# A change to a kernel

A Trainium2 kernel in raw Bass. Each change is traced through the code before it is run; then its result is given, and at the end why.

## The inputs

From the reference program:

~~~python
D_MODEL = 1024
BATCH = 1
SEQ = 256
DEPTH = 2
CTX_LEN = 256
GRID_W = 64
N_DIR = 2
N_BRANCH = 3
BRANCH_WIDTH = 512
RMS_EPS = 1e-6
NEG_INF = -1e30
RWKV_HEAD = 64
RWKV_HEADS = BRANCH_WIDTH // RWKV_HEAD
RWKV_DECAY_LORA = 64
RWKV_A_LORA = 64
RWKV_V_LORA = 32
RWKV_G_LORA = 128
RWKV_LNX_EPS = 64e-5
NA_HEAD = 64
NA_HEADS = BRANCH_WIDTH // NA_HEAD
NA_WIN_R = 8
NA_WIN_C = 16
NA_QC = 16
NA_BAND = NA_QC + NA_WIN_C
NA_NCB = GRID_W // NA_QC
MLSTM_HEADS = 4
MLSTM_DQK = 64
MLSTM_DV = BRANCH_WIDTH // MLSTM_HEADS
MLSTM_CHUNK = 64
GATE_CAP = 15.0
ROPE_ROT = MLSTM_DQK // 4
ROPE_BASE = 10000.0
N_EXPERTS = 64
TOP_K = 8
N_GROUPS = 8
TOPK_GROUPS = 4
D_EXPERT = 128
D_SHARED = 256
ROUTED_SCALE = 2.5
RWKV_COLS = 3 * BRANCH_WIDTH + N_DIR * RWKV_DECAY_LORA + N_DIR * RWKV_A_LORA + RWKV_G_LORA
NA_COLS = 3 * BRANCH_WIDTH
MLSTM_QK = MLSTM_HEADS * MLSTM_DQK
MLSTM_COLS = 2 * MLSTM_QK + 2 * BRANCH_WIDTH + 2 * N_DIR * MLSTM_HEADS
GATE_COLS = N_BRANCH * D_MODEL
~~~

The reference program's inputs, by name, type and shape:

~~~text
x: float32 [1, 256, 1024]
c: float32 [1, 1024]
ctx: float32 [1, 256, 1024]
c_ctx: float32 [1024]
w_ada: float32 [2, 1024, 6144]
b_ada: float32 [2, 6144]
norm1_g: float32 [2, 1024]
norm2_g: float32 [2, 1024]
w_in: float32 [2, 1024, 8080]
rw_mu: float32 [2, 1920]
rw_w0: float32 [2, 2, 512]
rw_w2: float32 [2, 2, 64, 512]
rw_a0: float32 [2, 2, 512]
rw_a2: float32 [2, 2, 64, 512]
rw_k_k: float32 [2, 512]
rw_k_a: float32 [2, 512]
rw_r_k: float32 [2, 8, 64]
rw_g2: float32 [2, 128, 512]
rw_lnx_g: float32 [2, 512]
rw_lnx_b: float32 [2, 512]
rw_v0: float32 [1, 512]
rw_v1: float32 [1, 512, 32]
rw_v2: float32 [1, 32, 512]
na_qn_g: float32 [2, 64]
na_kn_g: float32 [2, 64]
na_rpb: float32 [2, 8, 15, 31]
ml_i_bias: float32 [2, 2, 4]
ml_f_bias: float32 [2, 2, 4]
ml_norm_g: float32 [2, 512]
w_branch: float32 [2, 3, 512, 1024]
w_out: float32 [2, 1024, 1024]
moe_router: float32 [2, 1024, 64]
moe_bias: float32 [2, 64]
moe_w_gate: float32 [2, 64, 1024, 128]
moe_w_up: float32 [2, 64, 1024, 128]
moe_w_down: float32 [2, 64, 128, 1024]
sh_w_gate: float32 [2, 1024, 256]
sh_w_up: float32 [2, 1024, 256]
sh_w_down: float32 [2, 256, 1024]
~~~

## The kernel

This version passes the check below. Parts that the changes do not touch are left out, as marked.

~~~python
from contextlib import ExitStack
import numpy as np
import concourse.bass as bass
from concourse import mybir
F32 = mybir.dt.float32
U32 = mybir.dt.uint32
ALU = mybir.AluOpType
ACT = mybir.ActivationFunctionType
AX = mybir.AxisListType
P = 128
D = 1024
KD = D // P
SEQ = 256
CTX = 256
T = CTX + SEQ
DEPTH = 2
C = 512
KC = C // P
# ... lines 19 to 23 left out
ML_HEADS = 4
# ... lines 25 to 45 left out
R_T, K_T, V_T, WD_T, AD_T, GD_T, GATE_T = 0, 4, 8, 12, 13, 14, 15
NQ_T, NK_T, MQ_T, MK_T, MO_T = 0, 4, 8, 10, 12
PAR = {}
def _par_layout():
    at = 0
# ... lines 51 to 59 left out
    at = 0
# ... lines 61 to 69 left out
def constants():
    c = np.zeros((P, NCST), np.float32)
    def put(name, a):
        at, n = CST[name]
# ... lines 74 to 111 left out
    key, query = np.arange(P)[:, None], np.arange(P)[None, :]
# ... lines 113 to 117 left out
class Signal:
    def __init__(self, sem, base=0):
        self.sem = sem
        self.base = base
    def at(self, n):
        return self.base + n
    def advance(self, n):
        self.base += n
class Kit:
    def __init__(self, nc):
        self.nc, self.free, self.used, self.count = nc, [], [], 0
    def signals(self, *names, fresh=False):
        out = []
        for n in names:
            self.count += 1
            if fresh or not self.free:
                s = Signal(self.nc.alloc_semaphore(f"{n}_{self.count}"))
            else:
                s = self.free.pop(0)
            if not fresh:
                self.used.append(s)
            out.append(s)
        return out
# ... lines 141 to 143 left out
    def cst(self, name, rows=P):
        at, n = CST[name]
        return self.cst_sb[0:rows, at:at + n]
    def par(self, l, name, rows=P):
        at, n = PAR[name]
        return self.par_sb[0:rows, l * NPAR + at:l * NPAR + at + n]
# ... lines 150 to 154 left out
    at, g = {2: (1, "n1"), 3: (1, "n1"), 8: (4, "n2"), 9: (4, "n2")}[b]
# ... lines 156 to 182 left out
def stage_start(nc, k, x, h, pr):
# ... lines 184 to 189 left out
    with ExitStack() as ctx:
# ... lines 191 to 194 left out
        sg = ctx.enter_context(nc.sbuf_tensor("cv_sig", [P, KD, 2], F32))
# ... lines 196 to 201 left out
        with nc.Block(no_gpsimd_drain=True) as block:
            @block.sync
            def _(sp):
                sp.dma_start(cv[:], k.d_c).then_inc(cst_in.sem, 16)
                sp.dma_start(k.cst_sb[:], k.d_cst).then_inc(cst_in.sem, 16)
                sp.dma_start(k.par_sb[:], k.d_par).then_inc(cst_in.sem, 16)
                for i in range(2):
                    sp.dma_start(x[:, 4 * i:4 * i + 4], k.d_xin[:, 4 * i:4 * i + 4]).then_inc(x_in[i].sem, 16)
                for j in range(ADA_FIRST):
                    sp.dma_start(blocks[j], k.d_ada[0, j].rearrange("p (k n) -> p k n", k=KD)).then_inc(ada_in[j].sem, 16)
                load_projection(sp, k, 0, 0)
                load_projection(sp, k, 0, 1)
            @block.scalar
            def _(act):
                act.wait_ge(cst_in.sem, cst_in.at(48))
                act.activation(sg[:], cv[:], ACT.Sigmoid).then_inc(silu.sem, 1)
                for c in range(KD):
                    act.wait_ge(x_in[c // 4].sem, x_in[c // 4].at(16))
                    act.activation(tmp[:, c], x[:, c], ACT.Square).then_inc(sq_done.sem, 1)
                act.wait_ge(sum_done.sem, sum_done.at(1))
                act.activation(rstd[:], psS[:], ACT.Sqrt, scale=1.0 / D, bias=k.cst("eps")[:, 0:1]).then_inc(root_done.sem, 1)
                for j in range(ADA_FIRST):
                    act.wait_ge(block_done.sem, block_done.at(j + 1))
                    if j >= 2:
                        act.wait_ge(turned.sem, turned.at(j - 1))
                    act.activation(row[:, j % 2], ps[:, j % 2, 0:P], ACT.Copy).then_inc(row_out.sem, 1)
                act.wait_ge(scaled.sem, scaled.at(KD))
                act.wait_ge(ready.sem, ready.at(1))
                for c in range(KD):
                    act.activation(h[:, c, 0:CTX], tmp[:, c, 0:CTX], ACT.Identity, scale=k.mod[:, 0, 0, KD + c:KD + c + 1],
                                   bias=k.mod[:, 0, 0, c:c + 1])
            @block.tensor
            def _(pe):
                pe.wait_ge(cst_in.sem, cst_in.at(48))
                for c in range(KD):
                    pe.wait_ge(sq_done.sem, sq_done.at(c + 1))
# ... lines 238 to 255 left out
            def _(dve):
                dve.memset(ps[:], 0.0).then_inc(zeroed.sem, 1)
                dve.wait_ge(silu.sem, silu.at(1))
                dve.tensor_tensor(k.silu[:], sg[:], cv[:], ALU.mult).then_inc(silu.sem, 1)
                dve.wait_ge(root_done.sem, root_done.at(1))
                dve.reciprocal(rstd[:], rstd[:])
                dve.drain()
                for c in range(KD):
                    dve.tensor_tensor(tmp[:, c], x[:, c], rstd[:], ALU.mult).then_inc(scaled.sem, 1)
# ... lines 265 to 272 left out
                dve.memset(k.scratch[:, 0:1], 0.0).then_inc(ready.sem, 1)
# ... lines 274 to 282 left out
def stage_norm(nc, k, l, which, x, h, t0, x_home=None):
    sq_done, sum_done, root_done, scaled, h_done, x_saved = k.signals(
        "norm_sq", "norm_sum", "norm_root", "norm_scaled", "norm_h", "norm_x_saved")
    N = T - t0
    shift, scale = (0, 1) if which == 1 else (3, 4)
    with ExitStack() as ctx:
# ... lines 289 to 291 left out
        with nc.Block(no_gpsimd_drain=True) as block:
            if x_home is not None:
                @block.sync
                def _(sp):
                    load_projection(sp, k, l, 0)
                    load_projection(sp, k, l, 1)
                    sp.dma_start(x_home, x[:]).then_inc(x_saved.sem, 16)
                    sp.wait_ge(x_saved.sem, x_saved.at(16))
            @block.scalar
            def _(act):
                for c in range(KD):
                    act.activation(tmp[:, c, t0:T], x[:, c, t0:T], ACT.Square).then_inc(sq_done.sem, 1)
                act.wait_ge(sum_done.sem, sum_done.at(1))
                act.activation(rstd[:, t0:T], ps[:, 0:N], ACT.Sqrt, scale=1.0 / D, bias=k.cst("eps")[:, 0:1]
                               ).then_inc(root_done.sem, 1)
                for c in range(KD):
                    act.wait_ge(scaled.sem, scaled.at(c + 1))
                    for s in range(2):
                        if s * CTX >= t0:
                            last = act.activation(h[:, c, s * CTX:(s + 1) * CTX], tmp[:, c, s * CTX:(s + 1) * CTX],
                                                  ACT.Identity,
                                                  scale=k.mod[:, l, s, scale * KD + c:scale * KD + c + 1],
                                                  bias=k.mod[:, l, s, shift * KD + c:shift * KD + c + 1])
                    last.then_inc(h_done.sem, 1)
            @block.vector
            def _(dve):
                dve.wait_ge(root_done.sem, root_done.at(1))
                dve.reciprocal(rstd[:, t0:T], rstd[:, t0:T])
                dve.drain()
                for c in range(KD):
                    dve.tensor_tensor(tmp[:, c, t0:T], x[:, c, t0:T], rstd[:, t0:T], ALU.mult).then_inc(scaled.sem, 1)
            @block.tensor
            def _(pe):
                for c in range(KD):
                    pe.wait_ge(sq_done.sem, sq_done.at(c + 1))
                    last = pe.matmul(ps[:, 0:N], k.cst("ones"), tmp[:, c, t0:T], start=c == 0, stop=c == KD - 1)
                last.then_inc(sum_done.sem, 1)
# ... lines 329 to 332 left out
def stage_projection(nc, k, l, h, pr, pn, vna, vml):
# ... lines 334 to 336 left out
    late = {R_T + c for c in range(KC)} | {GD_T} | {16 + t for t in (*range(NQ_T, NQ_T + 4), MQ_T, MQ_T + 1, *range(MO_T, MO_T + 4))}
# ... lines 338 to 343 left out
    with ExitStack() as ctx:
# ... lines 345 to 352 left out
        with nc.Block(no_gpsimd_drain=True) as block:
            @block.sync
            def _(sp):
                def load_ada(a):
                    if a < NA:
                        if a >= 3:
                            sp.wait_ge(ada_summed.sem, ada_summed.at(a - 2))
                        sp.dma_start(aring[:, a % 3], k.d_ada[ada[a][0], ada[a][1]].rearrange("p (k n) -> p k n", k=KD)
                                     ).then_inc(ada_in[a % 3].sem, 16)
                sp.dma_start(k.d_h, h[:]).then_inc(h_saved.sem, 16)
                load_ada(0)
                load_ada(1)
                for j in range(2, NBLK):
                    load_ada(2 * j - 2)
                    sp.wait_ge(tile_done.sem, tile_done.at(4 * (j - 1)))
                    load_projection(sp, k, l, j)
                    load_ada(2 * j - 1)
                for a in range(2 * NBLK - 2, NA):
                    load_ada(a)
                sp.wait_ge(h_saved.sem, h_saved.at(16))
# ... lines 373 to 415 left out
            def _(act):
                def row_out(a):
                    act.wait_ge(ada_done.sem, ada_done.at(a + 1))
                    if a >= 2:
                        act.wait_ge(ada_turned.sem, ada_turned.at(a - 1))
                    act.activation(row[:, a % 2], psA[:, 0:P], ACT.Copy).then_inc(ada_out.sem, 1)
                for n in range(4 * NBLK):
                    act.wait_ge(tile_done.sem, tile_done.at(n + 1))
                    if n < 36:
                        dst = (pr if n < 16 else pn if n < 32 else vna)[:, n % (16 if n < 32 else 4), first(n):T]
                        act.activation(dst, ps[:, n % NB, first(n):T], ACT.Copy).then_inc(tile_out.sem, 1)
                    else:
                        act.activation(vml[:, n % 4, :, 0:P], ps[:, n % NB].rearrange("p (h v) -> p h v", h=ML_HEADS),
                                       ACT.Copy).then_inc(tile_out.sem, 1)
                    if NA and n % 2 and n > 1:
                        row_out(n // 2 - 1)
                if NA:
                    row_out(NA - 1)
            @block.vector
            def _(dve):
# ... lines 436 to 458 left out
                def finish(a):
# ... lines 460 to 466 left out
                    dve.memset(k.scratch[:, 0:1], 0.0).then_inc(ada_mod.sem, 1)
# ... lines 468 to 478 left out
def stage_attention(nc, k, l, pn, vna):
    qt0 = 0 if l == 0 else 2
    NP = HEADS // 2
# ... lines 482 to 490 left out
    with ExitStack() as ctx:
        def sb(name, shape):
            return ctx.enter_context(nc.sbuf_tensor(f"na_{name}{l}", shape, F32))
# ... lines 494 to 496 left out
        rk = sb("rk", [P, NP, T])
# ... lines 498 to 510 left out
        with nc.Block(no_gpsimd_drain=True) as block:
            @block.sync
            def _(sp):
                sp.dma_start(bias[:], k.d_nab[l].rearrange("p (h q n) -> p h q n", h=HEADS, q=2)
                             ).then_inc(bias_in.sem, 16)
            @block.scalar
            def _(act):
                for i in range(NP):
                    act.activation(ksq[:, i], pn[:, NK_T + i], ACT.Square).then_inc(sq_done.sem, 1)
                for i in range(NP):
                    act.wait_ge(ksum_ps.sem, ksum_ps.at(i + 1))
                    act.activation(rk[:, i], psS[:, i], ACT.Ln, scale=1.0 / HD, bias=k.cst("eps")[:, 0:1]
                                   ).then_inc(logged.sem, 1)
                act.wait_ge(qsum_ps.sem, qsum_ps.at(1))
                act.activation(rq[:, qt0:4], psQ[:, qt0:4], ACT.Ln, scale=1.0 / HD, bias=k.cst("eps")[:, 0:1]
                               ).then_inc(logged.sem, 1)
                for i in range(NP):
                    act.wait_ge(logged.sem, logged.at(i + 1))
                    act.activation(rk[:, i], rk[:, i], ACT.Exp, scale=-0.5).then_inc(rk_done.sem, 1)
                act.wait_ge(logged.sem, logged.at(NP + 1))
# ... lines 531 to 558 left out
            def _(dve):
# ... lines 560 to 566 left out
                for i in range(NP):
                    dve.wait_ge(rk_done.sem, rk_done.at(i + 1))
                    dve.scalar_tensor_tensor(out=pn[:, NK_T + i], in0=pn[:, NK_T + i], scalar=gain[:, 1:2],
                                             in1=rk[:, i], op0=ALU.mult, op1=ALU.mult).then_inc(normed.sem, 1)
# ... lines 571 to 588 left out
                def scaled(v):
# ... lines 590 to 603 left out
            def _(pe):
                for i in range(NP):
                    pe.wait_ge(sq_done.sem, sq_done.at(i + 1))
                    pe.matmul(psS[:, i], k.cst("blk"), ksq[:, i], start=True, stop=True).then_inc(ksum_ps.sem, 1)
# ... lines 608 to 658 left out
        for sg, n in zip((bias_in, sq_done, qsq_done, ksum_ps, qsum_ps, logged, rk_done, rq_done, normed, s_ps, s_out,
                          max_done, exp_done, t_done, pt_out, o_ps, o_scaled, o_turned, o_out),
                         (16, NP, NP, NP, 1, NP + 1, NP, 1, NP, NU, NU, NU, NU, 2 * NU, 2 * NU, 2 * NU, NU, NU, NU)):
            sg.advance(n)
def stage_mlstm(nc, k, l, pr, pn, vml, h1):
# ... lines 664 to 674 left out
    with ExitStack() as ctx:
        def sb(name, shape):
            return ctx.enter_context(nc.sbuf_tensor(f"ml_{name}{l}", shape, F32))
        def pp(name, shape):
            return ctx.enter_context(nc.psum_tensor(f"ml_{name}{l}", shape, F32))
# ... lines 680 to 696 left out
        sq = sb("sq", [P, ML_HEADS, 4, P])
# ... lines 698 to 702 left out
        psB = pp("psB", [P, 512])
# ... lines 704 to 724 left out
        with nc.Block(no_gpsimd_drain=True) as block:
            @block.sync
            def _(sp):
                for u in range(AHEAD_SLOTS):
                    load_gate(sp, k, l, u)
                sp.dma_start(mc[:], k.d_mlc).then_inc(cst_in.sem, 16)
                for u in range(AHEAD_SLOTS, AHEAD[l]):
                    load_gate(sp, k, l, u)
                sp.wait_ge(k.ahead_out.sem, k.ahead_out.at(HEAD + MID))
                sp.dma_start(k.d_gates[:, 0:HEAD + MID, c0:T], k.gates[:, 0:HEAD + MID]).then_inc(saved.sem, 16)
                sp.wait_ge(saved.sem, saved.at(16))
                sp.wait_ge(k.ahead_out.sem, k.ahead_out.at(NF))
                sp.dma_start(k.d_gates[:, HEAD + MID:NF, c0:T], k.gates[:, HEAD + MID:NF]).then_inc(saved.sem, 16)
                sp.wait_ge(saved.sem, saved.at(32))
            @block.gpsimd
            def _(pool):
                for d in range(2):
                    pool.memset(w[:, d], 0.0)
                pool.memset(vml[:, :, :, P:MV], 1.0).then_inc(zeroed.sem, 1)
            @block.scalar
            def _(act):
# ... lines 746 to 769 left out
                for u, (h, d) in enumerate(units):
# ... lines 771 to 783 left out
                    act.activation(bs[:, d, c0:T], psB[:, c0:T], ACT.Copy).then_inc(bs_done.sem, 1)
# ... lines 785 to 808 left out
            def _(dve):
# ... lines 810 to 833 left out
                dve.tensor_scalar(gc[:], g[:, 0:CTX], F[:, CTX - 1:CTX], None, ALU.add).then_inc(b_done.sem, 1)
# ... lines 835 to 895 left out
            def _(pe):
                for i in range(4):
                    if i >= 2:
                        pe.wait_ge(rot_done.sem, rot_done.at(i - 1))
                    pe.matmul(psT[:, i % 2, 0:SEQ], k.cst("perm"), pn[:, MQ_T + i, CTX:T],
# ... lines 901 to 915 left out
                def spread(u):
# ... lines 917 to 919 left out
                    pe.matmul(psB[:, c0:T], sel[:, d * 4 + h], b[:, c0:T], start=True, stop=True).then_inc(bb_done.sem, 1)
                def scores(h):
# ... lines 922 to 928 left out
                    for i in range(2):
                        last = pe.matmul(psA[:, 2, i * SEQ:(i + 1) * SEQ],
                                         pn[r:r + HD, kt, CTX + i * P:CTX + (i + 1) * P], pn[r:r + HD, qt, CTX:T],
# ... lines 932 to 963 left out
        for sg, n in zip((cap_in, tanh_done, sig_done, log_done, b_done, gt_ps, gt_done, rot_ps, rot_done, cst_in, zeroed,
# ... lines 965 to 967 left out
            sg.advance(n)
        for j, signal in enumerate(k.ahead_in):
            signal.advance(16 * len(range(j, AHEAD[l], AHEAD_SLOTS)))
        k.ahead_done.advance(AHEAD[l])
        k.ahead_out.advance(AHEAD[l])
def stage_rwkv_features(nc, k, l, pr, sg, aa, kk, ka, g):
    (w_in, mix_done, sum_done, own_done, shifted, act_done, lora_done, lora_out, vf_moved, kk_raw,
     ksq_done, ksum_done, kclamped, klogged, kroot_done, kk_done, ka_done) = k.signals(
        "rw_w_in", "rw_mix", "rw_shift_sum", "rw_shift_own", "rw_shifted", "rw_lora_in", "rw_lora", "rw_lora_out",
        "rw_vf", "rw_kk_raw", "rw_ksq", "rw_ksum", "rw_kclamped", "rw_klog", "rw_kroot", "rw_kk", "rw_ka")
    late = l == DEPTH - 1
    NS = 3
    order = [WD_T, AD_T, GD_T, *range(K_T, K_T + KC), *range(V_T, V_T + KC), *range(R_T, R_T + KC)]
# ... lines 981 to 983 left out
    def first(t):
        return CTX if late and (t == GD_T or R_T <= t < R_T + KC) else 0
# ... lines 986 to 990 left out
    with ExitStack() as ctx:
        def sb(name, shape):
            return ctx.enter_context(nc.sbuf_tensor(f"rf_{name}{l}", shape, F32))
# ... lines 994 to 998 left out
        sq = sb("sq", [P, KC, T])
# ... lines 1000 to 1008 left out
        with nc.Block(no_gpsimd_drain=True) as block:
            @block.sync
            def _(sp):
                sp.dma_start(lw[:], k.d_lora[l]).then_inc(w_in.sem, 16)
                if l:
                    sp.dma_start(vf[:], k.d_vf).then_inc(vf_moved.sem, 16)
                else:
                    sp.wait_ge(shifted.sem, shifted.at(VS + KC))
                    sp.dma_start(k.d_vf, pr[:, V_T:V_T + KC]).then_inc(vf_moved.sem, 16)
                    sp.wait_ge(vf_moved.sem, vf_moved.at(16))
            @block.scalar
            def _(act):
# ... lines 1021 to 1025 left out
                def job(n):
                    kind, d, c = jobs[n]
                    act.wait_ge(lora_done.sem, lora_done.at(n + 1))
                    if kind == "w":
                        last = act.activation(sg[:, d, c], ps[:, n % 4], ACT.Sigmoid,
                                              bias=k.par(l, "w0")[:, d * KC + c:d * KC + c + 1])
                    elif kind == "a":
                        last = act.activation(aa[:, d, c], ps[:, n % 4], ACT.Sigmoid,
                                              bias=k.par(l, "a0")[:, d * KC + c:d * KC + c + 1])
# ... lines 1035 to 1038 left out
                    else:
                        last = act.activation(vs[:, c], ps[:, n % 4], ACT.Sigmoid, bias=k.par(l, "v0")[:, c:c + 1])
# ... lines 1041 to 1055 left out
                for c in range(KC):
                    act.wait_ge(kclamped.sem, kclamped.at(c + 1))
                    act.activation(sq[:, c], sq[:, c], ACT.Ln).then_inc(klogged.sem, 1)
                for c in range(KC):
                    act.wait_ge(klogged.sem, klogged.at(c + 1))
                    act.activation(sq[:, c], sq[:, c], ACT.Exp, scale=-0.5).then_inc(kroot_done.sem, 1)
            @block.gpsimd
            def _(pool):
                for c in range(KC):
                    pool.wait_ge(shifted.sem, shifted.at(KS + c + 1))
                    pool.tensor_scalar(ka[:, c], pr[:, K_T + c], k.par(l, "ka")[:, c:c + 1], None, ALU.mult)
                    pool.wait_ge(kk_raw.sem, kk_raw.at(c + 1))
                    pool.tensor_scalar(pr[:, K_T + c], pr[:, K_T + c], oka[:, c:c + 1], None, ALU.mult
                                       ).then_inc(ka_done.sem, 1)
            @block.vector
            def _(dve):
                mu = k.par(l, "mu")
                dve.tensor_scalar(m1[:], mu, -1.0, 1.0, ALU.mult, ALU.add)
                dve.tensor_scalar(oka[:], k.par(l, "ka"), -1.0, 1.0, ALU.mult, ALU.add)
# ... lines 1075 to 1087 left out
                def raw(c):
                    dve.tensor_scalar(kk[:, c], pr[:, K_T + c], k.par(l, "kk")[:, c:c + 1], None, ALU.mult
                                      ).then_inc(kk_raw.sem, 1)
                def square(c):
                    dve.tensor_tensor(sq[:, c], kk[:, c], kk[:, c], ALU.mult).then_inc(ksq_done.sem, 1)
                def clamp(c):
                    dve.wait_ge(ksum_done.sem, ksum_done.at(c + 1))
                    dve.tensor_scalar(sq[:, c], psK[:, c], 1e-24, None, ALU.max).then_inc(kclamped.sem, 1)
# ... lines 1096 to 1116 left out
                if l:
                    dve.wait_ge(vf_moved.sem, vf_moved.at(16))
                    for c in range(KC):
                        dve.tensor_tensor(vf[:, c], vf[:, c], pr[:, V_T + c], ALU.subtract)
# ... lines 1121 to 1125 left out
                    for c in range(KC):
                        dve.tensor_tensor(pr[:, V_T + c], pr[:, V_T + c], vf[:, c], ALU.add)
                for c in range(KC):
                    dve.wait_ge(kroot_done.sem, kroot_done.at(c + 1))
                    dve.tensor_tensor(kk[:, c], kk[:, c], sq[:, c], ALU.mult).then_inc(kk_done.sem, 1)
                dve.wait_ge(ka_done.sem, ka_done.at(KC))
            @block.tensor
            def _(pe):
                pe.wait_ge(w_in.sem, w_in.at(16))
                pe.wait_ge(act_done.sem, act_done.at(2))
                for n, (kind, d, c) in enumerate(jobs):
                    if n == 8:
                        for i in range(KC):
                            pe.wait_ge(ksq_done.sem, ksq_done.at(i + 1))
                            pe.matmul(psK[:, i], k.cst("blk"), sq[:, i], start=True, stop=True).then_inc(ksum_done.sem, 1)
# ... lines 1141 to 1150 left out
                    elif kind == "v1":
                        pe.wait_ge(shifted.sem, shifted.at(VS + KC))
                        for i in range(KC):
                            last = pe.matmul(ps[0:32, n % 4], v1[:, i], pr[:, V_T + i], start=i == 0, stop=i == KC - 1)
# ... lines 1155 to 1158 left out
                    last.then_inc(lora_done.sem, 1)
        for x, n in zip((w_in, mix_done, sum_done, own_done, shifted, act_done, lora_done, lora_out, vf_moved, kk_raw,
                         ksq_done, ksum_done, kclamped, klogged, kroot_done, kk_done, ka_done),
                        (16, 1, NT, NT, NT, 2, len(jobs), len(jobs), 16, KC, KC, KC, KC, KC, KC, KC, KC)):
            x.advance(n)
def stage_rwkv_scan(nc, k, l, pr, pn, sg, aa, kk, ka, y):
    names = ("gates", "exps", "feats", "mats", "turned", "masked", "parts", "tok", "cmask", "x", "xi", "nn", "nout",
             "rhs", "rhsout", "u", "uout", "sy", "yout", "state")
# ... lines 1167 to 1172 stand in the diff
    outs = range(NCH if late else 0, NST)
    with ExitStack() as ctx:
        def sb(name, shape):
            return [ctx.enter_context(nc.sbuf_tensor(f"sc_{name}{l}{d}", shape, F32)) for d in range(2)]
        sgs = sb("sgs", [P, KC, L])
        F = sb("F", [P, KC, L])
        E = sb("E", [P, KC, L])
        R = sb("R", [P, KC, L])
# ... lines 1181 to 1189 left out
        at = sb("at", [P, KC, L])
        cm = [pr[:, WD_T:WD_T + 3].rearrange("p a (b c n) -> p (a b) c n", b=2, c=KC),
              ctx.enter_context(nc.sbuf_tensor(f"sc_cm{l}", [P, 6, KC, L], F32))[:]]
        N = sb("N", [P, KC, L])
# ... lines 1194 to 1198 left out
        S = sb("S", [P, KC, L])
# ... lines 1200 to 1218 left out
        def w(eng, d, name, n, count=1):
            s = sem[d][name]
            eng.wait_ge(s.sem, s.at(count + n * per_step[name]))
# ... lines 1222 to 1224 left out
        with nc.Block(no_gpsimd_drain=True) as block:
            @block.scalar
            def _(act):
# ... lines 1228 to 1235 left out
                def step(n):
# ... lines 1237 to 1241 left out
                    for m in range(1, 6):
# ... lines 1243 to 1255 left out
                        if m <= 2 and n + 1 < NST:
# ... lines 1257 to 1259 left out
                        act.activation(uv[d][0:HD, 0:HEADS:2], psU[d][0:HD], ACT.Copy)
                        act.activation(uv[d][HD:P, 1:HEADS:2], psU[d][HD:P], ACT.Copy).then_inc(sem[d]["uout"].sem, 1)
                    for d in range(2):
                        if n in outs:
                            w(act, d, "sy", n)
                            act.activation(y[:, d, :, columns(d, n)], psY[d], ACT.Copy
                                           ).then_inc(sem[d]["yout"].sem, 1)
                for d in range(2):
# ... lines 1268 to 1273 stand in the diff
                w(eng, d, "exps", n)
                eng.tensor_tensor(bb[d][:], kk[:, :, col], aa[:, d, :, col], ALU.mult)
                eng.tensor_tensor(kd[d][:], ka[:, :, col], aa[:, d, :, col], ALU.mult)
                eng.drain()
                eng.tensor_tensor(kd[d][:], kd[d][:], pr[:, K_T:K_T + KC, col], ALU.add)
                eng.tensor_tensor(o_ra[:, :, 0], pr[:, R_T:R_T + KC, col], ex[d][:, 0], ALU.mult)
                eng.tensor_tensor(o_ra[:, :, 1], kk[:, :, col], ex[d][:, 1], ALU.mult)
                eng.drain()
                for o, e in ((hat, 2), (pri, 3)):
                    eng.tensor_tensor(o[d][:, :, 0], bb[d][:], ex[d][:, e], ALU.mult)
                    eng.tensor_tensor(o[d][:, :, 1], kd[d][:], ex[d][:, e], ALU.mult)
                    last = eng.tensor_tensor(o[d][:, :, 2], bb[d][:], ex[d][:, e], ALU.mult)
                last.then_inc(sem[d]["feats"].sem, 1)
            @block.gpsimd
            def _(pool):
# ... lines 1289 to 1294 stand in the diff
                    dve.memset(S[d][:], 0.0).then_inc(sem[d]["state"].sem, 1)
                    dve.memset(k.scratch[:, d:d + 1], 0.0).then_inc(sem[d]["yout"].sem, 1)
                dve.drain()
                def cumulate(d, n):
                    col = columns(d, n)
                    dve.tensor_copy(sgs[d][:], sg[:, d, :, col])
                    dve.tensor_copy(vst[d][:], pr[:, V_T:V_T + KC, col])
                    dve.drain()
                    dve.tensor_tensor_scan(F[d][:].rearrange("p c n -> p (c n)"), k.cst("reset"),
# ... lines 1304 to 1314 left out
                def first_mask(d, n):
                    w(dve, d, "mats", n)
# ... lines 1317 to 1323 left out
                def step(n):
# ... lines 1325 to 1342 left out
                    for m in range(1, 6):
# ... lines 1344 to 1346 left out
                        if m <= 2 and n + 1 < NST:
# ... lines 1348 to 1354 left out
                    for d in range(2):
                        if n + 1 < NST:
# ... lines 1357 to 1359 left out
                    if n + 1 < NST:
# ... lines 1361 to 1379 left out
                for n in range(NST):
                    step(n)
            @block.tensor
            def _(pe):
                heads = [(h, h // 2, (h % 2) * HD) for h in range(HEADS)]
                def matrices(n):
                    for d in range(2):
# ... lines 1387 to 1393 left out
                        last.then_inc(sem[d]["mats"].sem, 1)
                def step(n):
# ... lines 1396 to 1445 left out
                    if n + 1 < NST:
# ... lines 1447 to 1464 left out
                                                 start=False, stop=hp == KC - 1)
                        last.then_inc(sem[d]["sy"].sem, 1)
                matrices(0)
                for n in range(NST):
                    step(n)
        for d in range(2):
            for n in names:
                if n == "yout":
# ... lines 1473 to 1496 stand in the diff
                    dve.tensor_tensor(y[:, 0, c, t0:T], y[:, 0, c, t0:T], y[:, 1, c, t0:T], ALU.add).then_inc(y_sum.sem, 1)
                for c in range(KC):
                    dve.wait_ge(mean_ps.sem, mean_ps.at(c + 1))
# ... lines 1500 to 1518 stand in the diff
                    dve.tensor_tensor(y[:, 0, c, t0:T], y[:, 0, c, t0:T], t1[:, c], ALU.add)
                    dve.drain()
                    dve.tensor_tensor(pr[:, R_T + c, t0:T], y[:, 0, c, t0:T], g[:, c, t0:T], ALU.mult
                                      ).then_inc(out_done.sem, 1)
            @block.scalar
            def _(act):
                for c in range(KC):
                    act.wait_ge(cen.sem, cen.at(c + 1))
                    act.activation(sq[:, c], y[:, 0, c, t0:T], ACT.Square).then_inc(sq_done.sem, 1)
                for c in range(KC):
                    act.wait_ge(var_ps.sem, var_ps.at(c + 1))
                    act.activation(root[:, c], psV[:, c, 0:N], ACT.Ln, scale=1.0 / HD, bias=k.cst("eps")[:, 1:2]
                                   ).then_inc(logged.sem, 1)
                for c in range(KC):
                    act.wait_ge(logged.sem, logged.at(c + 1))
                    act.activation(root[:, c], root[:, c], ACT.Exp, scale=-0.5).then_inc(root_done.sem, 1)
                for c in range(KC):
                    act.wait_ge(scaled.sem, scaled.at(c + 1))
                    act.activation(y[:, 0, c, t0:T], y[:, 0, c, t0:T], ACT.Identity, scale=k.par(l, "lg")[:, c:c + 1],
# ... lines 1538 to 1543 stand in the diff
                        pe.wait_ge(cen.sem, cen.at(c - 1))
                    pe.matmul(psM[:, c % 2, 0:N], k.cst("blk"), y[:, 0, c, t0:T], start=True, stop=True
                              ).then_inc(mean_ps.sem, 1)
# ... lines 1547 to 1560 stand in the diff
    (bw0, bw1, gw0, gw1, wo_in, x_in, hx_in, g_done, g_out, y_done, y_out, merged, o_done, x_done, ahead_in) = k.signals(
        "mg_b_in0", "mg_b_in1", "mg_g_in0", "mg_g_in1", "mg_wo_in", "mg_x_in", "mg_hx_in", "mg_gate", "mg_gate_out", "mg_y",
        "mg_y_out", "mg_merged", "mg_o", "mg_x", "mg_ahead_in")
    b_in, g_in = (bw0, bw1), (gw0, gw1)
    NG, NB = 3 * KD, 3 * KC
    A = AHEAD[l]
    M0 = A // 3
    with ExitStack() as ctx:
        ring = ctx.enter_context(nc.sbuf_tensor(f"mg_ring{l}", [P, 2, NG + NB, P], F32))
# ... lines 1570 to 1576 left out
        branch = (lambda c: pr[:, R_T + c, t0:T], lambda c: pn[:, NQ_T + c, t0:T], lambda c: pn[:, MO_T + c, t0:T])
        with nc.Block(no_gpsimd_drain=True) as block:
# ... lines 1579 to 1640 left out
            def _(act):
                for m in range(KD):
                    if m:
                        act.wait_ge(merged.sem, merged.at(m))
                    if m == 0:
                        act.wait_ge(ahead_in.sem, ahead_in.at(16))
                    for b in range(3):
                        u = 3 * m + b
                        if u < A:
                            act.activation(gate[:, b, 0:N], ahead[:, u], ACT.Sigmoid).then_inc(g_out.sem, 1)
                        else:
                            act.wait_ge(g_done.sem, g_done.at(u - A + 1))
                            act.activation(gate[:, b, 0:N], psG[:, b, 0:N], ACT.Sigmoid).then_inc(g_out.sem, 1)
            @block.vector
            def _(dve):
# ... lines 1656 to 1664 left out
                for m in range(KD):
                    dve.wait_ge(o_done.sem, o_done.at(m + 1))
                    for s in range(2):
                        if s * CTX >= t0:
                            last = dve.scalar_tensor_tensor(
                                out=x[:, m, s * CTX:(s + 1) * CTX], in0=psO[:, m % 2, s * CTX - t0:(s + 1) * CTX - t0],
                                scalar=k.mod[:, l, s, 2 * KD + m:2 * KD + m + 1], in1=x[:, m, s * CTX:(s + 1) * CTX],
                                op0=ALU.mult, op1=ALU.add)
                    last.then_inc(x_done.sem, 1)
        for s, n in zip((bw0, bw1, gw0, gw1, wo_in, x_in, hx_in, g_done, g_out, y_done, y_out, merged, o_done, x_done, ahead_in),
                        (64, 64, 16 * len(range(M0 + M0 % 2, KD, 2)), 16 * len(range(M0 + (M0 + 1) % 2, KD, 2)),
                         16, 16, 16, 24 - A, 24, 24, 24, 8, 8, 8, 16)):
            s.advance(n)
# ... lines 1678 to 1686 left out
def stage_moe(nc, k, l, x, t0, gj, ring, h):
    N = T - t0
    NTT = N // P
    NE, GS = E_ROUTED, E_ROUTED // GROUPS
    NH, NP, NU, UNITS = expert_units(l)
# ... lines 1692 to 1694 left out
    (wr_in, sw_in, scored, score_out, picked, mask_ps, mask_out, rank_ps, keyed, key_ps, ordered, order_ps, order_out,
     ht_ps, ht_out, ht_moved, gu_done, sig_done, act_done, d_done, x_done, listed, list_ps, count_ps, gj_done) = k.signals(
# ... lines 1697 to 1699 left out
    loop = k.signals(*[f"xp_w{j}" for j in range(RING)], *[f"xp_g{j}" for j in range(AHEAD)],
                     *[f"xp_st{j}" for j in range(OUT)], fresh=True)
    w_in, g_in, stored = loop[0:RING], loop[RING:RING + AHEAD], loop[RING + AHEAD:]
    (table, rows_clear, waited, turned, xt_out, xg_done, xs_done, xa_done, flipped, flip_out, y_done, out0, out1, next_list,
     next_ps, next_out) = k.signals("xp_table", "xp_clear", "xp_waited", "xp_turned", "xp_xt", "xp_gu", "xp_sig", "xp_act", "xp_flip",
                          "xp_flip_out", "xp_y", "xp_out0", "xp_out1", "xp_next", "xp_next_ps", "xp_next_out", fresh=True)
    with ExitStack() as ctx:
        def sb(name, shape, dt=F32):
            return ctx.enter_context(nc.sbuf_tensor(f"rt_{name}{l}", shape, dt))
        xg = sb("xg", [P, AHEAD, D])
        xt = sb("xt", [P, 2, KD, SLOTS])
        sg = sb("sg", [P, 2, P])
# ... lines 1712 to 1740 left out
        key = sb("key", [P, 1])
# ... lines 1742 to 1785 left out
        with nc.Block() as block:
# ... lines 1787 to 1816 left out
            def _(pool):
                pool.memset(k.scratch[:, 0:1], 0.0).then_inc(y_done.sem, NU)
                pool.memset(k.scratch[:, 1:2], 0.0).then_inc(turned.sem, AHEAD)
                pool.memset(k.scratch[:, 2:3], 0.0).then_inc(out0.sem, 1)
                pool.memset(k.scratch[:, 3:4], 0.0).then_inc(out1.sem, 1)
# ... lines 1822 to 1975 left out
            def _(act):
# ... lines 1977 to 1989 left out
                with act.Fori(0, R) as r:
# ... lines 1991 to 1998 left out
                    def sigmoid(u):
                        act.wait_ge(xg_done.sem, n_at(r, u) + 1)
                        act.activation(sg[:, u % 2], psG[:, u % 2, 0:P], ACT.Sigmoid).then_inc(xs_done.sem, 1)
# ... lines 2002 to 2015 left out
            def _(dve):
# ... lines 2017 to 2089 left out
                dve.tensor_scalar(key[:], rank[:, N - 1:N], float(NE), k.cst("ecol"), ALU.mult, ALU.subtract)
                dve.drain()
                dve.tensor_scalar(dg[:], k.cst("ident", NE)[:, 0:NE], key[0:NE], None, ALU.mult).then_inc(keyed.sem, 1)
# ... lines 2093 to 2099 left out
                dve.tensor_scalar(gt, psKey, key[:], None, ALU.is_gt)
# ... lines 2101 to 2159 left out
                for c in range(KD):
                    dve.wait_ge(d_done.sem, d_done.at(c + 1))
                    for s in range(2):
                        if s * CTX >= t0:
                            last = dve.scalar_tensor_tensor(
                                out=x[:, c, s * CTX:(s + 1) * CTX], in0=psY[:, c % 2, s * CTX - t0:(s + 1) * CTX - t0],
                                scalar=k.mod[:, l, s, 5 * KD + c:5 * KD + c + 1], in1=x[:, c, s * CTX:(s + 1) * CTX],
# ... lines 2167 to 2169 left out
                with dve.Fori(0, R) as r:
                    def activate(u):
                        dve.wait_ge(xs_done.sem, n_at(r, u) + 1)
                        dve.tensor_tensor(sg[:, u % 2], sg[:, u % 2], psG[:, u % 2, 0:P], ALU.mult)
                        dve.drain()
                        dve.tensor_tensor(a[:, u % 2], sg[:, u % 2], psG[:, u % 2, P:2 * P], ALU.mult
# ... lines 2176 to 2211 left out
        for s, n in zip((wr_in, sw_in, scored, score_out, picked, mask_ps, mask_out, rank_ps, keyed, key_ps, ordered,
# ... lines 2213 to 2215 left out
            s.advance(n)
def stage_combine(nc, k, l, x, t0, gj):
    N = T - t0
# ... lines 2219 to 2221 left out
    y_in = k.signals(*[f"cb_y{j}" for j in range(SL)])
    summed, turned, x_done, out_done = k.signals("cb_summed", "cb_turned", "cb_x", "cb_out")
    with ExitStack() as ctx:
# ... lines 2225 to 2228 left out
        with nc.Block() as block:
            @block.sync
            def _(sp):
                for m in range(NL):
                    if m >= SL:
                        sp.wait_ge(summed.sem, summed.at(PER * (m - SL + 1)))
                    sp.dma_start(yg[:, m % SL], d_y[m // (NL // NTT), m % (NL // NTT)]).then_inc(y_in[m % SL].sem, 16)
                if l == DEPTH - 1:
                    sp.wait_ge(x_done.sem, x_done.at(NTT))
                    sp.dma_start(k.d_out, x[:, :, CTX:T]).then_inc(out_done.sem, 16)
                    sp.wait_ge(out_done.sem, out_done.at(16))
            @block.vector
            def _(dve):
                def residual(tt):
                    dve.wait_ge(turned.sem, turned.at(tt + 1))
                    s = (t0 + tt * P) // CTX
# ... lines 2245 to 2269 left out
            def _(pe):
                for tt in range(NTT):
                    pe.wait_ge(summed.sem, summed.at(8 * (tt + 1)))
                    if tt >= 2:
                        pe.wait_ge(x_done.sem, x_done.at(tt - 1))
                    for c in range(KD):
                        last = pe.transpose(ps[:, tt % 2, c], acc[:, tt % 2, c * P:(c + 1) * P], k.cst("ident"))
                    last.then_inc(turned.sem, 1)
        for j in range(SL):
            y_in[j].advance(16 * NL // SL)
        for s, n in zip((summed, turned, x_done, out_done), (8 * NTT, NTT, NTT, 16 * (l == DEPTH - 1))):
            s.advance(n)
def hybrid_backbone_kernel(nc, d):
    k = Kit(nc)
    k.d_cst, k.d_par, k.d_mlc, k.d_xin, k.d_c, k.d_ada = (d[n] for n in ("cst", "par", "mlc", "xin", "c", "ada"))
# ... lines 2285 to 2292 left out
    with ExitStack() as top:
        def keep(name, shape, dt=F32):
            return top.enter_context(nc.sbuf_tensor(name, shape, dt))
        k.cst_sb = keep("cst", [P, NCST])
        k.par_sb = keep("par", [P, DEPTH * NPAR])
        k.mod = keep("mod", [P, DEPTH, 2, 6 * KD])
        k.scratch = keep("scratch", [P, 8])
        k.silu = keep("cv_silu", [P, KD, 2])
        k.win_in = k.signals("win_in0", "win_in1", fresh=True)
        k.ahead_in = k.signals("ahead_in0", "ahead_in1", fresh=True)
        k.ahead_done, k.ahead_out = k.signals("ahead_done", "ahead_out", fresh=True)
        pn = keep("pn", [P, 16, T])
        x = pn[:, NK_T:NK_T + KD]
        for l in range(DEPTH):
            t0 = 0 if l < DEPTH - 1 else CTX
            with ExitStack() as lay:
                pr = lay.enter_context(nc.sbuf_tensor(f"pr{l}", [P, 16, T], F32))
                with ExitStack() as mix:
# ... lines 2311 to 2313 left out
                    with nc.sbuf_tensor(f"win_ring{l}", [P, 2, KD, 512], F32) as win_ring:
# ... lines 2315 to 2326 left out
                with ExitStack() as rw:
                    def big(name, shape):
                        return rw.enter_context(nc.sbuf_tensor(f"{name}{l}", shape, F32))
                    sg = big("decay", [P, 2, KC, T])
                    aa = big("aa", [P, 2, KC, T])
                    kk = big("kkn", [P, KC, T])
                    ka = big("kka", [P, KC, T])
                    g = big("gg", [P, KC, T])
                    stage_rwkv_features(nc, k, l, pr, sg, aa, kk, ka, g)
# ... lines 2336 to 2342 stand in the diff
                    k.end_stage()
            NTT = (T - t0) // P
            with nc.sbuf_tensor(f"gj{l}", [P, NTT * 8], F32) as gj:
                with nc.sbuf_tensor(f"moe_ring{l}", [P, RING, 3 * KD, P], F32) as ring:
                    h = ring[:, RING - 4:RING - 2].rearrange("p s c n -> p (s c n)")[:, 0:KD * T].rearrange(
                        "p (c t) -> p c t", c=KD)
                    stage_norm(nc, k, l, 2, x, h, t0)
                    k.end_stage()
# ... lines 2351 to 2354 left out
def layout(i):
# ... lines 2356 to 2368 left out
    r, kk, v, lora, nq, nk_, nv, mq, mk, mv, mo, gates = [w[:, :, o[j]:o[j + 1]] for j in range(12)]
    gt = np.zeros((DEPTH, D, P), f)
    gt[:, :, 0:8], gt[:, :, 32:40] = gates[:, :, 0:8], gates[:, :, 8:16]
    blocks = [r, kk, v, np.concatenate([lora, gt], -1), nq, nk_, np.concatenate([mq, mk], -1), mo, nv, mv]
# ... lines 2373 to 2379 left out
    par = []
    for l in range(DEPTH):
        ib, fb = np.zeros((P, 1), f), np.zeros((P, 1), f)
        ib[0:8, 0], fb[32:40, 0] = a["ml_i_bias"][l].reshape(8), a["ml_f_bias"][l].reshape(8)
        par += [tiles(a["norm1_g"][l]), tiles(a["norm2_g"][l]), tiles(a["b_ada"][l]), tiles(a["rw_mu"][l]),
# ... lines 2385 to 2388 left out
    out["par"] = np.concatenate(par, 1)
# ... lines 2390 to 2432 left out
~~~

## The check

Each version is built for the chip and then run in the instruction-level simulator with its race detector on. The run must end, and the outputs must be finite and agree with the reference within bounds. A version can fail by a data race, a semaphore race, a deadlock, NaN or inf, wrong values, a read of memory that it has not written, or a refusal by the build. The simulator fills memory that was never written with NaN and refuses most reads of bytes that still belong to an earlier tile. The race detector takes semaphore waits and drains, with what follows from them, as order. Queue order serves between TensorE's matmuls and transposes, except in the row-tile case below; on another engine it does not order a compute instruction's write after an earlier compute instruction's read, whatever the distance. It also counts as data races, when nothing orders them, two engines on one PSUM bank and 32-partition quadrant, reads included; two matmuls from different row tiles of one tiling mode into one bank and quadrant; and two Pool instructions in which different Q7 cores both read or both write the same 16 partitions, the cores being counted from each operand's start partition. A wait on an engine's compute instruction covers its earlier compute instructions. Most reads of SBUF or PSUM bytes last written under another tensor's name are refused, padding included.

## Change 1, to the kernel above

~~~diff
--- before.py
+++ after.py
@@ -1167,6 +1167,7 @@
     per_step = dict(gates=1, exps=1, feats=1, mats=1, turned=1, masked=1, parts=1, tok=1, cmask=3, x=6, xi=6, nn=5,
                     nout=5, rhs=1, rhsout=1, u=1, uout=1, sy=1, yout=1, state=1)
     sem = [dict(zip(names, k.signals(*[f"scan{d}_{n}" for n in names]))) for d in range(2)]
+    (bonus_done,) = k.signals("scan_bonus")
     NCH = SEQ // L
     NST = T // L
     late = l == DEPTH - 1
@@ -1268,6 +1269,7 @@
                     exponentials(d, 0)
                 for n in range(NST):
                     step(n)
+                act.wait_ge(bonus_done.sem, bonus_done.at(1))
             def operands(eng, d, n):
                 col = columns(d, n)
                 o_ra = ra[n % 2][d]
@@ -1289,6 +1291,24 @@
                 for n in range(1, NST):
                     for d in range(2):
                         operands(pool, d, n)
+                for d in range(2):
+                    w(pool, d, "mats", NST - 1)
+                b0 = CTX if late else 0
+                for c in range(KC):
+                    both, key = aa[:, 0, c, b0:T], pr[:, K_T + c, b0:T]
+                    pool.tensor_tensor(both, both, aa[:, 1, c, b0:T], ALU.add)
+                    pool.drain()
+                    pool.tensor_tensor(both, both, ka[:, c, b0:T], ALU.mult)
+                    pool.drain()
+                    pool.tensor_tensor(both, both, key, ALU.add)
+                    pool.drain()
+                    pool.tensor_tensor(both, both, key, ALU.add)
+                    pool.drain()
+                    pool.tensor_scalar(both, both, k.par(l, "rk")[:, c:c + 1], None, ALU.mult)
+                    pool.drain()
+                    pool.tensor_tensor(kk[:, c, b0:T], both, pr[:, R_T + c, b0:T], ALU.mult)
+                pool.drain()
+                pool.memset(k.scratch[:, 4:5], 0.0).then_inc(bonus_done.sem, 1)
             @block.vector
             def _(dve):
                 for d in range(2):
@@ -1473,24 +1493,21 @@
                     sem[d][n].advance(y_read(NST))
                 else:
                     sem[d][n].advance(per_step[n] * NST + (n == "state"))
-def stage_rwkv_readout(nc, k, l, pr, aa, ka, g, y):
-    (y_sum, mean_ps, cen, sq_done, var_ps, logged, root_done, both_a, bon_in, bon_ps, bon_out, scaled, affine, out_done) = \
-        k.signals("ro_ysum", "ro_mean", "ro_centred", "ro_sq", "ro_var", "ro_log", "ro_root", "ro_both_a", "ro_bonus_in",
-                  "ro_bonus", "ro_bonus_out", "ro_scaled", "ro_affine", "ro_out")
+        bonus_done.advance(1)
+def stage_rwkv_readout(nc, k, l, pr, bonus, g, y):
+    (y_sum, mean_ps, cen, sq_done, var_ps, logged, root_done, bon_ps, bon_out, scaled, affine, out_done) = k.signals(
+        "ro_ysum", "ro_mean", "ro_centred", "ro_sq", "ro_var", "ro_log", "ro_root", "ro_bonus", "ro_bonus_out", "ro_scaled",
+        "ro_affine", "ro_out")
     t0 = 0 if l == 0 else CTX
     N = T - t0
     with ExitStack() as ctx:
         def sb(name, n):
             return ctx.enter_context(nc.sbuf_tensor(f"ro_{name}{l}", [P, n, N], F32))
-        sq, root, bon, t1 = sb("sq", KC), sb("root", KC), sb("bon", KC), sb("t1", KC)
+        sq, root, t1 = sb("sq", KC), sb("root", KC), sb("t1", KC)
         psM = ctx.enter_context(nc.psum_tensor(f"ro_psM{l}", [P, 2, 512], F32))
         psV = ctx.enter_context(nc.psum_tensor(f"ro_psV{l}", [P, KC, 512], F32))
         psB = ctx.enter_context(nc.psum_tensor(f"ro_psB{l}", [P, 2, 512], F32))
         with nc.Block(no_gpsimd_drain=True) as block:
-            @block.gpsimd
-            def _(pool):
-                for c in range(KC):
-                    pool.tensor_tensor(t1[:, c], aa[:, 0, c, t0:T], aa[:, 1, c, t0:T], ALU.add).then_inc(both_a.sem, 1)
             @block.vector
             def _(dve):
                 for c in range(KC):
@@ -1500,19 +1517,11 @@
                     dve.scalar_tensor_tensor(out=y[:, 0, c, t0:T], in0=psM[:, c % 2, 0:N], scalar=-1.0 / HD,
                                              in1=y[:, 0, c, t0:T], op0=ALU.mult, op1=ALU.add).then_inc(cen.sem, 1)
                 for c in range(KC):
-                    dve.wait_ge(both_a.sem, both_a.at(c + 1))
-                    dve.tensor_tensor(t1[:, c], t1[:, c], ka[:, c, t0:T], ALU.mult)
-                    dve.drain()
-                    dve.scalar_tensor_tensor(out=t1[:, c], in0=pr[:, K_T + c, t0:T], scalar=2.0, in1=t1[:, c],
-                                             op0=ALU.mult, op1=ALU.add)
-                    dve.drain()
-                    dve.scalar_tensor_tensor(out=bon[:, c], in0=t1[:, c], scalar=k.par(l, "rk")[:, c:c + 1],
-                                             in1=pr[:, R_T + c, t0:T], op0=ALU.mult, op1=ALU.mult).then_inc(bon_in.sem, 1)
+                    dve.wait_ge(bon_ps.sem, bon_ps.at(c + 1))
+                    dve.tensor_tensor(t1[:, c], psB[:, c % 2, 0:N], pr[:, V_T + c, t0:T], ALU.mult).then_inc(bon_out.sem, 1)
                 for c in range(KC):
                     dve.wait_ge(root_done.sem, root_done.at(c + 1))
                     dve.tensor_tensor(y[:, 0, c, t0:T], y[:, 0, c, t0:T], root[:, c], ALU.mult).then_inc(scaled.sem, 1)
-                    dve.wait_ge(bon_ps.sem, bon_ps.at(c + 1))
-                    dve.tensor_tensor(t1[:, c], psB[:, c % 2, 0:N], pr[:, V_T + c, t0:T], ALU.mult).then_inc(bon_out.sem, 1)
                 for c in range(KC):
                     dve.wait_ge(affine.sem, affine.at(c + 1))
                     dve.drain()
@@ -1538,6 +1547,13 @@
                                    bias=k.par(l, "lb")[:, c:c + 1]).then_inc(affine.sem, 1)
             @block.tensor
             def _(pe):
+                def bonus_sum(c):
+                    if c >= 2:
+                        pe.wait_ge(bon_out.sem, bon_out.at(c - 1))
+                    pe.matmul(psB[:, c % 2, 0:N], k.cst("blk"), bonus[:, c, t0:T], start=True, stop=True
+                              ).then_inc(bon_ps.sem, 1)
+                bonus_sum(0)
+                bonus_sum(1)
                 for c in range(KC):
                     pe.wait_ge(y_sum.sem, y_sum.at(c + 1))
                     if c >= 2:
@@ -1547,14 +1563,9 @@
                 for c in range(KC):
                     pe.wait_ge(sq_done.sem, sq_done.at(c + 1))
                     pe.matmul(psV[:, c, 0:N], k.cst("blk"), sq[:, c], start=True, stop=True).then_inc(var_ps.sem, 1)
-                for c in range(KC):
-                    pe.wait_ge(bon_in.sem, bon_in.at(c + 1))
-                    if c >= 2:
-                        pe.wait_ge(bon_out.sem, bon_out.at(c - 1))
-                    pe.matmul(psB[:, c % 2, 0:N], k.cst("blk"), bon[:, c], start=True, stop=True
-                              ).then_inc(bon_ps.sem, 1)
-        for x in (y_sum, mean_ps, cen, sq_done, var_ps, logged, root_done, both_a, bon_in, bon_ps, bon_out, scaled, affine,
-                  out_done):
+                bonus_sum(2)
+                bonus_sum(3)
+        for x in (y_sum, mean_ps, cen, sq_done, var_ps, logged, root_done, bon_ps, bon_out, scaled, affine, out_done):
             x.advance(KC)
 def stage_merge(nc, k, l, pr, pn, x, h, t0, x_source):
     N = T - t0
@@ -2336,7 +2347,7 @@
                     k.end_stage()
                     stage_rwkv_scan(nc, k, l, pr, pn, sg, aa, kk, ka, sg)
                     k.end_stage()
-                    stage_rwkv_readout(nc, k, l, pr, aa, ka, g, sg)
+                    stage_rwkv_readout(nc, k, l, pr, kk, g, sg)
                     k.end_stage()
                 with nc.sbuf_tensor(f"h2_{l}", [P, KD, T], F32) as h:
                     stage_merge(nc, k, l, pr, pn, x, h, t0, k.d_x if l else k.d_xin)
~~~

### Trace

1. Hunks in order.
- Scan signals: `(bonus_done,) = k.signals("scan_bonus")` adds one recycled semaphore beside the 40 of the scan.
- Scan ACT: the last act becomes a wait for `bonus_done.at(1)`.
- Scan Pool: two waits on "mats", then six operations for each of four `c`, in place on `aa[:, 0, c]`, ending in `kk[:, c, b0:T]`, then a memset of scratch column 4.
- Scan end: `bonus_done.advance(1)`.
- Readout signature and signals: `bonus` replaces `aa, ka`; `both_a` and `bon_in` go; `bon` goes; the Pool block goes.
- Readout DVE: the `t1` product moves ahead of the `scaled` loop.
- Readout PE: `bonus_sum(0)` and `(1)` come first, `(2)` and `(3)` after the variance matmuls.
- Caller: passes `kk`.

2. Does Pool overwrite `aa[:, 0]` or `kk` while something still reads them? The printed readers are `operands`. Pool runs it for n = 1..NST-1. Its last instruction for each d increments "feats". Line `w(pool, d, "mats", NST - 1)` evaluates to `s.at(1 + (NST - 1))`, which is base + NST, for both d. "mats" goes up once per d and n by the tensor engine, at `last.then_inc(sem[d]["mats"].sem, 1)`. The wait lines inside `matrices` are left out, but the matmuls consume what "feats" announces. So mats NST follows feats NST, and that follows Pool's earlier reads. Pool queue order alone does not order the write after those reads, but the `drain` after them in `operands` does. The round trip through PE supplies the order as well.

3. What about n = 0, which is absent from Pool's range? Its operands must come from another engine, by all signs DVE, on a left-out line. Its reads of `kk` and `aa` precede its feats increment, which mats step 0 needs. Step 0 precedes step NST-1 on PE. Both d are awaited, so both sets of `kk` reads are covered. Whether some other left-out scan line reads `aa` or `kk` cannot be seen. The printed DVE lines (`cumulate`) read neither.

4. Pool chain by hand, c = 0, l = 0, b0 = 0. Add aa1 into aa0, drain; multiply by ka, drain; add key, drain; add key, drain; multiply by rk, drain; multiply by R into `kk[:, 0]`. Every read after write has a drain between. c = 1 starts without a drain, but it touches `aa[:, 0, 1]` and `aa[:, 1, 1]`, while the unfinished instruction touches `aa[:, 0, 0]`, `pr[:, R_T]` and `kk[:, 0]`; these are disjoint. c = 3 is followed by `pool.drain()` and the memset. All operands start at partition 0 with 128 rows, so each Q7 core stays on its own 16 partitions. The warning in the Trainium skill's GPSIMD Engine Reference, that consecutive Pool instructions are no barrier between cores, has no cross-partition read to bite on.

5. Are the values the same? Old: ((a0+a1)·ka + 2·K)·rk·R. New: ((a0+a1)·ka + K + K)·rk·R. These differ only by rounding. In layer 1 b0 = CTX = 256 and the readout reads `bonus[:, c, t0:T]` with t0 = 256. In layer 0 both are 0. K and R are written by features, and R in the last layer from CTX on, by `first`. `ka`, K and R are not altered by the printed scan code. `cm[0]` lies on pr tiles 12 to 14, away from R (0..3), K (4..7) and V (8..11).

6. Operand legality: Pool sees only SBUF fp32. `tensor_scalar` with a `k.par` column is the form features uses on Pool. The memset target column 4 lies within `[P, 8]`, and the printed scan memsets touch columns 0 and 1 only.

7. Does the block end before Pool is finished, given `no_gpsimd_drain=True`? `act.wait_ge(bonus_done.sem, bonus_done.at(1))` holds ACT until the memset, which comes behind the drain. The next block's readers of `kk`, and the DVE write of `pr[:, R_T + c]` after Pool's reads, are thereby behind it. Could ACT's wait block the scan? It comes after ACT's last step, and Pool waits only for exps and mats, all produced before it. PE computes step NST-1's mats within step NST-2, without needing anything ACT would do after its loop. There is no cycle.

8. Semaphore accounts. `bonus_done` gets one increment and advances 1. Readout has twelve names and twelve strings in matching order. `bon_ps` gets four increments (c = 0..3) and `bon_out` four, and both advance KC = 4. The waits on `both_a` and `bon_in` left together with their increments. One more semaphore at most is allocated; the total cannot be formed from the printed lines, though one is little growth.

9. Readout order, hunting for a deadlock. PE issues bonus 0 and 1 with no wait, then means 0..3 with `cen` 1 and 2 required for c = 2 and 3, then variance 0..3, which needs `sq_done` 4. DVE finishes all four y sums and all four `cen` before it touches `bon_ps`, so the means and squares never wait on the bonus loop. DVE c = 0 and 1 consume `bon_ps` 1 and 2. At c = 2 it waits for 3, which PE gives after the variance, having needed `bon_out` 1. c = 3 needs `bon_out` 2, already there. Then DVE waits on `root_done`, fed by ACT from `var_ps`. It all runs through.

10. PSUM. psM takes 2 banks, psV 4, psB 2, which is 8 in total as before. N = 512 fp32 is exactly 2 KiB. Bonus 2 goes into the bank of bonus 0 only after `bon_out` 1, whose DVE read of that bank is complete. Bonus 3 waits for 2. While DVE reads `c % 2 = 0`, PE can write only the other psB bank, psM or psV. The PSUM page of the Trainium skill asks for separation by bank and quadrant, which this keeps. Each matmul has `start=True`, and no two groups share an open bank.

11. `t1` now has DVE as sole writer. Its read, `y + t1`, sits behind the `dve.drain()` after the affine wait; the DRAIN warning of the VectorE page is thus answered by an explicit drain. The `scaled` multiply reads y written by `cen`; the path cen → sq_done → var_ps → logged → root_done orders both that read and ACT's square read. PE's mean read of y ended before `mean_ps`.

12. Names: `bonus` is tensor `kkn{l}`, allocated in the outer stack and written under that name by Pool over exactly the range PE reads. `bon`, `aa` and `ka` have no remaining use in the readout shown.

13. Weighing: no fault was found. The riskiest new access is Pool's in-place write to `aa[:, 0]` and `kk` inside the running scan. It is closed by `w(pool, d, "mats", NST - 1)` for both d, and its results by ACT's wait on `bonus_done`. Remaining doubt lies in left-out scan lines that might read `kk` or `aa`. The forecast is a pass.

Verdict before the run: it passes the check (chance of passing: 90 in 100).

### Result

The version passed the check. It also gave the right result on a Trainium2 chip.

## Why change 1 passed

A near version failed with a data race:

~~~text
RaceCondition: Single-core race (core 0)
READ(kkn0) without proper synchronization with prior op WRITE(kkn0) which is Pool instruction #194, but this READ is only synchronized with Pool instructions through #193.
Prior Instruction I-4378 :  PL TensorTensor out=[dt.float32@kkn0_set+1536:[[2048, 128], [1, 512]]] in=[dt.float32@aa0_set+1536:[[4096, 128], [1, 512]], dt.float32@pr0_set+1536:[[8192, 128], [1, 512]]] op=AluOpType.mult 
[cut]
~~~

From that version to this one:

~~~diff
--- before.py
+++ after.py
@@ -1168,4 +1168,5 @@
                     nout=5, rhs=1, rhsout=1, u=1, uout=1, sy=1, yout=1, state=1)
     sem = [dict(zip(names, k.signals(*[f"scan{d}_{n}" for n in names]))) for d in range(2)]
+    (bonus_done,) = k.signals("scan_bonus")
     NCH = SEQ // L
     NST = T // L
@@ -1269,4 +1270,5 @@
                 for n in range(NST):
                     step(n)
+                act.wait_ge(bonus_done.sem, bonus_done.at(1))
             def operands(eng, d, n):
                 col = columns(d, n)
@@ -1306,4 +1308,6 @@
                     pool.drain()
                     pool.tensor_tensor(kk[:, c, b0:T], both, pr[:, R_T + c, b0:T], ALU.mult)
+                pool.drain()
+                pool.memset(k.scratch[:, 4:5], 0.0).then_inc(bonus_done.sem, 1)
             @block.vector
             def _(dve):
@@ -1490,4 +1494,5 @@
                 else:
                     sem[d][n].advance(per_step[n] * NST + (n == "state"))
+        bonus_done.advance(1)
 def stage_rwkv_readout(nc, k, l, pr, bonus, g, y):
     (y_sum, mean_ps, cen, sq_done, var_ps, logged, root_done, bon_ps, bon_out, scaled, affine, out_done) = k.signals(
~~~

The easiest place to break was the end of the scan block, which is opened with `no_gpsimd_drain=True`. Pool's last product, `pool.tensor_tensor(kk[:, c, b0:T], both, pr[:, R_T + c, b0:T], ALU.mult)`, is read in the next stage by `bonus_sum`. The near version had no drain, signal or wait after it.

Its message names that write: offset 1536 with 512 elements in `kkn0` is c = 3, since 3 × 512 = 1536. The read was ordered only through Pool instruction #193, while the write is #194. The reader is cut from the message; it is likely the matmul of `bonus_sum(3)`.

Here `pool.drain()` and the memset with `.then_inc(bonus_done.sem, 1)` follow the write, and ACT ends with `act.wait_ge(bonus_done.sem, bonus_done.at(1))`. ACT therefore cannot leave the block before all of Pool's products have landed. `bonus_done.advance(1)` keeps the base right when the semaphore is reused.

The deciding rule comes from the message and the check's text: a read needs a wait or drain that covers the write. On the other side, `w(pool, d, "mats", NST - 1)` keeps Pool's overwrites behind the printed `operands` reads of `kk` and `aa`.

The trace in hindsight. The forecast was right. Step 7 decided it: it asked whether the block could end before Pool finished, and closed that with the drain, the memset and ACT's wait, the lines that the near version lacked.

Steps 2, 3 and 7 rested partly on left-out lines: the waits inside `matrices`, the n = 0 operands, and where in PE's `step` the next `matrices` call stands. Step 13 left open a hidden scan reader of `kk` or `aa`. The pass settles that no such reader races in the checker, and the right result on the chip agrees for the values.

To carry over. When work for a later stage moves onto Pool at the end of a block opened with `no_gpsimd_drain=True`, check that something orders its last write before the next stage's readers, such as a signal on that write, or on a compute instruction after it, that another engine waits for before the block ends.
